# A change to a kernel

A Trainium2 kernel in Tile. Each change is traced through the code before it is run; then its result is given, and at the end why.

## The inputs

From the reference program:

~~~python
D_MODEL = 1024
BATCH = 1
SEQ = 512
DEPTH = 1
GLA_HEADS = 4
GLA_DK = 128
GLA_DV = 256
GLA_GATE_RANK = 16
GLA_TAU = 16.0
GLA_CHUNK = 64
NSA_HEADS = 8
NSA_GROUPS = 2
NSA_REP = NSA_HEADS // NSA_GROUPS
NSA_DH = 64
NSA_CMP_LEN = 32
NSA_CMP_STRIDE = 16
NSA_SLC_LEN = 64
NSA_N_SEL = 16
NSA_WINDOW = 512
NSA_Q_BLOCK = 128
D_FF = 2816
RMS_EPS = 1e-6
NEG = -1e30
GLA_QK_W = GLA_HEADS * GLA_DK
GLA_V_W = GLA_HEADS * GLA_DV
NSA_Q_W = NSA_HEADS * NSA_DH
NSA_KV_W = NSA_GROUPS * NSA_DH
NSA_GATE_W = NSA_HEADS * 3
IN_SPLITS = (GLA_QK_W, GLA_QK_W, GLA_V_W, GLA_V_W, GLA_GATE_RANK,
             NSA_Q_W, NSA_KV_W, NSA_KV_W, NSA_KV_W, NSA_KV_W, NSA_KV_W, NSA_KV_W,
             NSA_GATE_W, D_MODEL, D_MODEL)
IN_WIDTH = 4 * GLA_QK_W // 2 + 2 * GLA_V_W + GLA_GATE_RANK + NSA_Q_W + 6 * NSA_KV_W + NSA_GATE_W + 2 * D_MODEL
CHUNK = 64
MIX_WIDTH = D_MODEL
CONV_A_WIDTH = D_MODEL // 4
CONV_A_K = 3
CONV_B_WIDTH = D_MODEL // 4
CONV_B_K = 31
SB_HEAD_DIM = 64
def setup_inputs(seed=0):
    out = dict(first_inputs(seed))
    for name, value in second_inputs(seed + 1).items():
        if name != "x":
            out[name + "_2"] = value
    return out
def setup_inputs(seed=0):
    import zlib
    import numpy as np
    out = dict(_drawn_inputs(seed))
    spreads = {}
    factors = {'nsa_cmp_pe_k': 8.0,
     'g_attn_2': 4.689,
     'b_conv_b_2': 64.0,
     'ln_b_g_2': 64.0,
     'ln_b_b_2': 64.0,
     'g_ffn_2': 24.55,
     'g_final_2': 8.075}
    for name, (base, spread) in spreads.items():
        noise = np.random.default_rng([zlib.crc32(name.encode()), seed]).standard_normal(out[name].shape)
        drawn = base * np.exp(spread * noise) if base else spread * noise
        out[name] = jnp.asarray(drawn.astype(out[name].dtype))
    for name, factor in factors.items():
        out[name] = (out[name] * factor).astype(out[name].dtype)
    return out
~~~

## The kernel

This version passes the check below. Parts that the changes do not touch are left out, as marked.

~~~python
from contextlib import ExitStack
import concourse.bass as bass
import concourse.tile as tile
from concourse import mybir
from concourse._compat import with_exitstack
F32 = mybir.dt.float32
F32R = mybir.dt.float32r
BF16 = mybir.dt.bfloat16
I32 = mybir.dt.int32
AF = mybir.ActivationFunctionType
OP = mybir.AluOpType
AX = mybir.AxisListType
# ... lines 13 to 18 stand in the diff
    tc: tile.TileContext,
    x: bass.AP,
    norm_mix_pre: bass.AP,
# ... lines 22 to 24 left out
    w_in: bass.AP,
# ... lines 26 to 53 left out
):
    nc = tc.nc
    V, A, P = nc.vector, nc.scalar, nc.gpsimd
    mm = nc.tensor.matmul
# ... lines 58 to 60 left out
    w_in, gla_w_alpha2 = w_in[0], gla_w_alpha2[0]
    w_proj_gla, w_proj_nsa, w_out = w_proj_gla[0], w_proj_nsa[0], w_out[0]
    w_ffn_gate, w_ffn_up, w_ffn_down = w_ffn_gate[0], w_ffn_up[0], w_ffn_down[0]
    w_in_2, w_out_2, w_ff1_2, w_ff2_2 = w_in_2[0], w_out_2[0], w_ff1_2[0], w_ff2_2[0]
    H0, H1 = slice(0, 512), slice(512, 1024)
# ... lines 66 to 71 stand in the diff
    def load_x(t):
        xt = base.tile([128, 1024], F32, name="xt", tag=f"x{t}")
        nc.sync.dma_start(xt, x[t * 128:(t + 1) * 128, :])
        return xt
    def gain(src):
        g = base.tile([128, 1024], F32, name="gain", tag="gain", bufs=2)
# ... lines 78 to 97 stand in the diff
        hi = base.tile(shape, F32R, name="whi", tag="whi", bufs=4)
        lo = base.tile(shape, F32R, name="wlo", tag="wlo", bufs=4)
        A.copy(hi, st)
        lo_eng[0].tensor_tensor(out=lo, in0=st, in1=hi.bitcast(F32), op=OP.subtract)
        return hi, lo
    lo_eng = [V]
    def stage(shape):
        return base.tile(shape, F32, name="wst", tag="wst", bufs=4)
    def load(w, k0, kt, c0, n, step=1):
        st = stage([128, kt, n])
        if step == 1:
            nc.sync.dma_start(st, w[k0 * 128:(k0 + kt) * 128, c0:c0 + n].rearrange("(k p) c -> p k c", p=128))
        else:
            for i in range(kt):
                k = k0 + i * step
                nc.sync.dma_start(st[:, i], w[k * 128:(k + 1) * 128, c0:c0 + n])
        return split_w(st, [128, kt, n])
    def load_cols(w, c0, kt=8, n=128):
        return load(w, 0, kt, c0, n)
    def split_psum(hi, lo, src, scale=None):
        if scale is None:
            A.copy(hi, src)
            V.tensor_tensor(lo, src, hi.bitcast(F32), OP.subtract)
        else:
            A.activation(hi, src, AF.Copy, scale=scale)
            V.scalar_tensor_tensor(lo, src, scale, hi.bitcast(F32), OP.mult, OP.subtract)
    def proj_T(acc, w, hT, cols=slice(0, 128), ts=slice(0, 512)):
        wh, wl = w
        xh, xl = hT
        nk = wh.shape[1]
        for k in range(nk):
# ... lines 129 to 134 stand in the diff
            accs.append(ps(tag))
            ws.append(load_cols(w, c0))
            proj_T(accs[i], ws[i], hT, ts=slice(0, 256))
            if i in (0, 2):
                flush()
        for acc, w in zip(accs, ws):
            proj_T(acc, w, hT, ts=slice(256, 512))
        return accs
    def nat_mm(aT, acc, t, chunks, mid=lambda: None):
        s = slice(t * 128, (t + 1) * 128)
        seq = [(k, j, w) for ks, w in chunks for j, k in enumerate(ks)]
        for i, (k, j, (wh, wl)) in enumerate(seq):
            ah, al = aT(k)
            mm(acc, ah[:, s], wh[:, j, :], start=i == 0, stop=False)
            mm(acc, ah[:, s], wl[:, j, :], start=False, stop=False)
# ... lines 150 to 155 stand in the diff
    def nat_half(aT, w, ks, fin, half, c0=0):
        chunks = []
        for i in range(0, len(ks), 2):
            kk = ks[i:i + 2]
            chunks.append((kk, load(w, kk[0], len(kk), c0 + half * 512, 512, step=max(kk[-1] - kk[0], 1))))
        for t in range(4):
            acc = ps("mm", "nat")
            nat_mm(aT, acc, t, chunks, lambda: flush(2))
            fin(t, half, acc)
    def small(name, n=1, bufs=12):
        return base.tile([128, n], F32, name=name, tag=f"small{n}", bufs=bufs)
# ... lines 167 to 171 left out
        st[half] = sq
# ... lines 173 to 182 left out
    def new_hT():
        return (base.tile([128, 8, 512], F32R, name="hTh", tag="hTh"),
                base.tile([128, 8, 512], F32R, name="hTl", tag="hTl"))
    def norm_T(t, g, hT):
        xn = base.tile([128, 1024], F32, name="xn", tag="xn", bufs=2)
        st = {}
        for h in range(2):
            half_sq(X[t][:, HALF[h]], h, st)
        r = rstd2(st)
        for h in range(2):
            V.scalar_tensor_tensor(xn[:, HALF[h]], X[t][:, HALF[h]], r, g[:, HALF[h]], OP.mult, OP.mult)
        def to_hT():
            for h in range(2):
                tp = ps("pt", "tp").rearrange("p (k t) -> p k t", k=4)
                for k in range(4):
                    nc.tensor.transpose(tp[:, k, :], xn[:, (h * 4 + k) * 128:(h * 4 + k + 1) * 128], ident)
                s = (slice(None), slice(h * 4, h * 4 + 4), slice(t * 128, (t + 1) * 128))
                split_psum(hT[0][s], hT[1][s], tp)
        pending.append(to_hT)
    pending = []
    def flush(least=1):
        if len(pending) >= least:
            pending.pop(0)()
    def table(name):
        tc.keep_in_program_order(A.preload_act_table_set(name))
    OFF = dict(gq=0, gk=512, gv=1024, gr=2048, ga=3072, nq=3088, kc=3600, vc=3728, ks=3856,
               vs=3984, kw=4112, vw=4240, gate=4368, mg=4392, mn=5416)
# ... lines 210 to 218 stand in the diff
        def mk(name, dt=F32, shape=(128, 512), tag=None, bufs=1):
            return b.tile(list(shape), dt, name=name, tag=tag or name, bufs=bufs)
        return p, mk
    def close(p):
        p.__exit__(None, None, None)
    p1, to = pool("p1")
    VS = to("VS", F32R, (128, 4, 2, 2, 2, 64))
    VF = to("VF", shape=(128, 4, 64))
# ... lines 227 to 229 left out
    oN = to("oN", shape=(128, 4, 512))
    KC = to("KC", F32R, (128, 2, 2, 32))
    VCB = [to(f"vcb{g}", F32R, (128, 4, 2, 64)) for g in range(2)]
    P.memset(causal, 1)
# ... lines 234 to 247 stand in the diff
        V.tensor_copy(misc[:, t, :], acc[:, 256:NM])
# ... lines 249 to 254 stand in the diff
    nc.sync.dma_start(wa[0:16], gla_w_alpha2)
    nc.sync.dma_start(wa[16:17], gla_b_alpha)
    rst = tg("rst")
# ... lines 258 to 262 left out
    gng = to("gng", shape=(128, 2))
    nc.sync.dma_start(gng, gla_norm_g.rearrange("o (a p) -> p (o a)", p=128))
    vG = [base.tile([128, 1024], F32, name="vG", tag="gain" if t < 2 else "xn", bufs=2) for t in range(4)]
# ... lines 266 to 273 left out
    V.tensor_scalar(gates, gates, 1.0, 0.5, op0=OP.add, op1=OP.mult)
# ... lines 275 to 277 left out
    for hd in range(4):
# ... lines 279 to 283 left out
        A.activation(e, e, AF.Exp, scale=-1.0)
        A.activation(e, e, AF.Ln, bias=1.0)
        V.scalar_tensor_tensor(l, zp, 0.0, e, OP.min, OP.subtract)
        la.append(l)
    natural(hT_k, w_in, list(range(8)), fin_v, c0=OFF["gv"])
# ... lines 289 to 291 left out
        for k0 in (0, 4):
# ... lines 293 to 311 left out
        A.activation(eb, b, AF.Exp, scale=1.0 / 16)
        A.activation(enb, b, AF.Exp, scale=-1.0 / 16)
        V.tensor_tensor(ed.rearrange("p (c t) -> p c t", t=64), b3[:, :, 63:64].to_broadcast([128, 8, 64]), b3,
                        OP.subtract)
        A.activation(ed, ed, AF.Exp, scale=1.0 / 16)
# ... lines 317 to 348 left out
                o = ps("pt", "og")
# ... lines 350 to 368 left out
    for nm, s1, spe in (("k", nsa_cmp_w1_k, nsa_cmp_pe_k), ("v", nsa_cmp_w1_v, nsa_cmp_pe_v)):
# ... lines 370 to 373 left out
        pt = ps("pt", "pept")
# ... lines 375 to 386 left out
    def compress_in(nm):
        acc = ps()
        proj_T(acc, load_cols(w_in, OFF["kc" if nm == "k" else "vc"]), hT)
        Xc = to("Xc" + nm, shape=(128, 16, 2, 32), tag="SGp2" if nm == "k" else "SGp3")
        P.memset(Xc[:, :, :, 31:32], 0.0)
        for g in range(2):
            for a in range(2):
                src = acc[g * 64:(g + 1) * 64, :]
                src = bass.AP(tensor=src.tensor, offset=src.offset + a,
# ... lines 396 to 401 stand in the diff
               start=l == 0, stop=l == 15)
        th = tg("th", shape=(64, 64), bufs=2)
# ... lines 404 to 417 stand in the diff
            pv = ps("s", "pv")
            mm(pv[:, 0:64], hr.rearrange("p a n -> p (a n)"), w2v, start=True, stop=True)
# ... lines 420 to 432 stand in the diff
    P.iota(negd, pattern=[[1, 512]], base=-384, channel_multiplier=-1, allow_small_or_imprecise_dtypes=True)
    P.affine_select(out=negd, in_=negd, compare_op=OP.is_ge, fill=-BIG, base=384,
                    pattern=[[-1, 512]], channel_multiplier=1)
    PCT = [(tn(f"PCh{g}", F32R), tn(f"PCl{g}", F32R)) for g in range(2)]
    KH = {(br, g): tn(f"KH{br}{g}", F32R) for br in "sw" for g in range(2)}
    KL = {(br, g): tn(f"KL{br}{g}", F32R) for br in "sw" for g in range(2)}
    QSp = [base.tile([128, 2, 512], F32R, name="QSp", tag=f"x{i}") for i in range(4)]
    QS = [QSp[h // 2][:, h % 2] for h in range(8)]
    for i in range(4):
        acc = ps()
        proj_T(acc, load_cols(w_in, OFF["nq"] + i * 128), hT)
        for u in range(2):
            s, o = slice(u * 64, u * 64 + 64), slice(64 - u * 64, 128 - u * 64)
# ... lines 446 to 454 stand in the diff
            for u in range(2):
# ... lines 456 to 461 stand in the diff
    P.iota(negc, pattern=[[-128, 4], [16, 32]], base=31, channel_multiplier=-1,
           allow_small_or_imprecise_dtypes=True)
    P.affine_select(out=negc, in_=negc, compare_op=OP.is_ge, fill=-BIG, base=-31,
# ... lines 465 to 469 left out
    P.affine_select(out=valid, in_=valid, compare_op=OP.is_ge, fill=0.0, base=-31,
                    pattern=[[0, 1]], channel_multiplier=1)
    pct = [ps("pt", f"pct{g}") for g in range(2)]
    for j in range(4):
        sc = ps("s", "sc")
        s3 = sc.rearrange("p (h a n) -> p h a n", h=8, a=2)
# ... lines 476 to 481 stand in the diff
        V.tensor_tensor(tcx, tcx, s3[:, :, 0], OP.add)
        V.tensor_reduce(st[:, 0], tcx, axis=AX.X, op=OP.max)
        V.tensor_tensor(tcx, tcx, st[:, 0, :, None].to_broadcast([128, 8, 32]), OP.subtract)
        A.activation(tcx, tcx, AF.Exp)
        V.tensor_reduce(st[:, 1], tcx, axis=AX.X, op=OP.add)
        V.reciprocal(st[:, 2], st[:, 1])
        V.tensor_tensor(st[:, 2], st[:, 2], gview[:, j, :, 0], OP.mult)
        if j == 0:
            V.tensor_scalar(st[:, 2], st[:, 2], valid, None, op0=OP.mult)
        V.tensor_tensor(tcx, tcx, st[:, 2, :, None].to_broadcast([128, 8, 32]), OP.mult)
        for g in range(2):
            nc.tensor.transpose(pct[g][:, j * 128:(j + 1) * 128],
                                tcx[:, 4 * g:4 * g + 4, :].rearrange("p h n -> p (h n)"), ident)
    for g in range(2):
# ... lines 496 to 508 stand in the diff
            n = 128 * (j + 1)
            w = max(n, 256)
            sp = ps("s", "sp")
            q = QS[h][:, j * 128:(j + 1) * 128]
# ... lines 513 to 527 stand in the diff
            for j in range(b, 4):
                nc.tensor.transpose(pt[:, (j - b) * 128:(j - b + 1) * 128],
                                    tt[j][:, b * 128:(b + 1) * 128], ident)
            if b < 3:
# ... lines 532 to 578 stand in the diff
    ON = (t4("ONh", F32R, (128, 4, 512)), t4("ONl", F32R, (128, 4, 512)))
# ... lines 580 to 585 stand in the diff
            m = 2 * c + u
# ... lines 587 to 600 stand in the diff
        proj_T(acc, load_cols(w_proj_gla, m * 128), OG)
        V.scalar_tensor_tensor(SG[m], SG[m], 1.0, acc, OP.add, OP.mult)
        V.scalar_tensor_tensor(SG[m], SG[m], 0.5, SN[m], OP.mult, OP.add)
        mh, ml = t4(f"MXh{m}", F32R), t4(f"MXl{m}", F32R)
        A.activation(mh, SG[m], AF.Copy, scale=0.5)
        V.scalar_tensor_tensor(ml, SG[m], 0.5, mh.bitcast(F32), OP.mult, OP.subtract)
# ... lines 607 to 618 left out
    X = [load_x(t) for t in range(4)]
    hT = new_hT()
    g_ffn1 = gain(norm_ffn_pre)
    stat = [{} for _ in range(4)]
    def fin_mix(t, half, acc):
        post_norm_T(t, half, acc, [FX[t][:, 0], FX[t][:, 1]], g_post, g_ffn1, hT, stat[t], V)
# ... lines 625 to 630 stand in the diff
    V.tensor_copy(identb, ident)
    smask = tc3("smask", BF16, (128, 128))
    P.memset(smask, 0.0)
    P.affine_select(out=smask, in_=smask, compare_op=OP.is_gt, fill=-SBIG, base=0,
# ... lines 635 to 637 left out
    def conv_weights():
        for src, dst, k in ((w_conv_a_2, cwa, 3), (w_conv_b_2, cwb, 31)):
            cn = t2("cn", shape=(k, 256))
            nc.sync.dma_start(cn, src[0])
            for a in range(2):
                pt = ps("pt", "cwt")
# ... lines 644 to 646 left out
    for i, src in enumerate((b_conv_b_2, ln_b_g_2, ln_b_b_2)):
# ... lines 648 to 653 left out
    for gi, js in enumerate(groups):
# ... lines 655 to 657 left out
        for j in js:
            if gi == 0 and j < 2:
                ag, au = acc[2 * j], acc[2 * j + 1]
            else:
                ag, au = ps(), ps()
# ... lines 663 to 669 left out
            ah, al = t2("ah", F32R, bufs=10), t2("al", F32R, bufs=10)
            A.copy(ah, sg)
            V.tensor_tensor(al, sg, ah.bitcast(F32), OP.subtract)
            act[j] = (ah, al)
        last = gi == len(groups) - 1
        if last:
            hT = new_hT()
            g_next = gain(g_attn_2)
        def fin_ffn(t, half, acc, gi=gi, last=last):
            f = FA[t][:, HALF[half]]
            if gi == 0:
                A.copy(f, acc)
            else:
                V.tensor_tensor(f, f, acc, OP.add)
            if last:
                post_norm_T(t, half, f, [FA[t][:, H0], FA[t][:, H1]], g_post, g_next, hT, stat[t],
# ... lines 686 to 721 stand in the diff
            mm(z[:, 0:n], QF[i][r, j * 128:(j + 1) * 128], KF[i][r, 0:n], start=True, stop=False)
            mm(z[:, n - 128:n], identb, smask, start=False, stop=True)
            e = t3("sbe", bufs=3)
            L = t3("sbL", bufs=2)
            p = t3(f"sbP{j}", shape=(128, n), bufs=2)
            A.activation(e[:, 0:n], z[:, 0:n], AF.Abs)
            A.activation(e[:, 0:n], e[:, 0:n], AF.Exp, scale=-1.0)
            A.activation(e[:, 0:n], e[:, 0:n], AF.Ln, bias=1.0)
            V.scalar_tensor_tensor(L[:, 0:n], z[:, 0:n], 0.0, e[:, 0:n], OP.min, OP.subtract)
            V.tensor_tensor_scan(e[:, 0:n - 1][:, ::-1], z[:, 1:n][:, ::-1], L[:, 0:n - 1][:, ::-1], SBIG,
# ... lines 732 to 763 stand in the diff
        V.tensor_tensor(YL[k], src, YH[k].bitcast(F32), OP.subtract)
    cb = [t3(f"cb{a}") for a in range(2)]
    G = [t3(f"G{a}", shape=(128, 544)) for a in range(2)]
    def log_sigmoid(dst, src, e):
        A.activation(e, src, AF.Abs)
        A.activation(e, e, AF.Exp, scale=-1.0)
        A.activation(e, e, AF.Ln, bias=1.0)
        V.scalar_tensor_tensor(dst, src, 0.0, e, OP.min, OP.subtract)
    def sigmoid(src):
        th = t3("gth")
# ... lines 774 to 781 stand in the diff
    def conv_b(a, k):
        src = G[a][:, 2 + k:514 + k]
        if k == 0:
# ... lines 785 to 791 stand in the diff
            for a in range(2):
                nc.tensor.transpose(pt[:, a * 128:(a + 1) * 128], cb[a][:, t * 128:(t + 1) * 128], ident)
            st = t3("lst", bufs=2, shape=(128, 6))
            mv = t3("lmv", bufs=2, shape=(128, 2))
# ... lines 796 to 803 stand in the diff
                nc.tensor.transpose(yn[:, t * 128:(t + 1) * 128], ln[t][:, a * 128:(a + 1) * 128], ident)
            y = t3("lny", tag="gac")
            A.activation(y, yn, AF.Identity, scale=cvec[:, 1, a:a + 1], bias=cvec[:, 2, a:a + 1])
# ... lines 807 to 817 stand in the diff
        A.copy(c, pc)
        V.tensor_tensor(m[:, 32:544], c, ph, OP.mult)
        V.tensor_scalar(c, m[:, 30:542], cwa[:, a, 0:1], None, op0=OP.mult)
        V.scalar_tensor_tensor(c, m[:, 31:543], cwa[:, a, 1:2], c, OP.mult, OP.add)
        V.scalar_tensor_tensor(c, m[:, 32:544], cwa[:, a, 2:3], c, OP.mult, OP.add)
        V.tensor_tensor(c, c, pb, OP.mult)
        split_y(a, c)
    def fin_add(t, half, acc):
        V.tensor_tensor(X[t][:, HALF[half]], X[t][:, HALF[half]], acc, OP.add)
    taps = [(a, k) for a in range(2) for k in range(31)]
    def conv_taps(n):
        for _ in range(min(n, len(taps))):
            conv_b(*taps.pop(0))
    def yT(k):
        return YH[k], YL[k]
    accs = first_tiles([(w_in_2, 1280, "mm"), (w_in_2, 1792, "mm"), (w_in_2, 1024, "mm"), (w_in_2, 768, "s")])
# ... lines 834 to 862 stand in the diff
        fin_add(t, half, acc)
        if half:
            norm_T(t, g_next, hT)
# ... lines 866 to 871 stand in the diff
    xg = {}
    for gi in range(4):
        act = {}
        js = list(range(gi * 8, gi * 8 + 8))
        if gi == 0:
            first = first_tiles([(w_ff1_2, j * 128, "mm" if j < 3 else "s") for j in range(4)])
        for j in js:
# ... lines 879 to 886 left out
            ah, al = t4("ah", F32R, bufs=10), t4("al", F32R, bufs=10)
# ... lines 888 to 890 left out
        def fin_ff2(t, half, acc, gi=gi):
# ... lines 892 to 914 left out
def kernel(**inputs):
# ... lines 916 to 922 left out
    for name in _INS:
        a = _np.ascontiguousarray(inputs[name])
        arrays[f"in_{name}_dram"] = a
        args.append(nc.dram_tensor(f"in_{name}_dram", a.shape, _mybir.dt.from_np(a.dtype), kind="ExternalInput").ap())
    for i, (shape, dtype) in enumerate(_OUTS):
        dt = _mybir.dt.from_np(_np.dtype(dtype))
        args.append(nc.dram_tensor(f"out_{i}_dram", shape, dt, kind="ExternalOutput").ap())
# ... lines 930 to 934 left out
~~~

## The check

Each version is built for the chip and then run in the instruction-level simulator with its race detector on. The run must end, and the outputs must be finite and agree with the reference within bounds. A version can fail by a data race, a semaphore race, a deadlock, NaN or inf, wrong values, a read of memory that it has not written, or a refusal by the build. The simulator fills memory that was never written with NaN and refuses most reads of bytes that still belong to an earlier tile. Tile gives a tile its slot at its first write; tiles of one tag take their slots in the order in which the code first writes them, while other ready work may be reordered; a deadlock over slots is found when the kernel is built. The race detector takes semaphore waits and drains, with what follows from them, as order. Queue order serves between TensorE's matmuls and transposes, except in the row-tile case below; on another engine it does not order a compute instruction's write after an earlier compute instruction's read, whatever the distance. It also counts as data races, when nothing orders them, two engines on one PSUM bank and 32-partition quadrant, reads included; two matmuls from different row tiles of one tiling mode into one bank and quadrant; and two Pool instructions in which different Q7 cores both read or both write the same 16 partitions, the cores being counted from each operand's start partition. A wait on an engine's compute instruction covers its earlier compute instructions. Most reads of SBUF or PSUM bytes last written under another tensor's name are refused, padding included.

## Change 1, to the kernel above

~~~diff
--- before.py
+++ after.py
@@ -13,6 +13,7 @@
 PSUM = bass.MemoryType.PSUM
 BIG = 1.0e30
 SBIG = 2.0 ** 100
+DBG = {}
 @with_exitstack
 def kernel_body(
     ctx: ExitStack,
@@ -66,6 +67,9 @@
     HALF = (H0, H1)
     base = ctx.enter_context(tc.tile_pool(name="base", bufs=1))
     psum = ctx.enter_context(tc.tile_pool(name="psum", bufs=1, space=PSUM))
+    def tap(name, ap):
+        if name in DBG:
+            nc.sync.dma_start(DBG[name], ap)
     BANKS = dict(mm=3, s=2, pt=2, o=1)
     def ps(tag="mm", name="ps"):
         return psum.tile([128, 512], F32, name=name, tag=tag, bufs=BANKS[tag])
@@ -78,20 +82,17 @@
         nc.sync.dma_start(g, src.to_broadcast([128, 1024]))
         return g
     X = [load_x(0)]
-    grow = base.tile([1, 1024], F32, name="grow", tag="xn", bufs=2)
-    nc.sync.dma_start(grow, norm_mix_pre)
-    X += [load_x(t) for t in range(1, 4)]
-    row1 = base.tile([1, 128], F32, name="row1")
-    V.memset(row1, 1.0)
-    g_pre = base.tile([128, 1024], F32, name="gain", tag="gain", bufs=2)
-    for h in range(2):
-        gp = ps("pt", "gp")
-        mm(gp, row1, grow[:, HALF[h]], start=True, stop=True)
-        V.tensor_copy(g_pre[:, HALF[h]], gp)
+    g_pre = gain(norm_mix_pre)
+    X.append(load_x(1))
     ident = base.tile([128, 128], F32, name="ident")
     P.memset(ident, 0.0)
     P.affine_select(out=ident, in_=ident, compare_op=OP.not_equal, fill=1.0, base=0,
                     pattern=[[-1, 128]], channel_multiplier=1)
+    zero = base.tile([128, 512], BF16, name="zero", tag="wst", bufs=4)
+    V.memset(zero, 0.0)
+    warm = ps("s", "warm")
+    for _ in range(16):
+        mm(warm, zero[:, 0:128], zero, start=True, stop=True)
     nhalf = base.tile([128, 4], F32, name="nhalf")
     P.memset(nhalf, -0.5)
     def split_w(st, shape):
@@ -129,6 +130,15 @@
             mm(acc[:, ts], wh[:, k, cols], xh[:, k, ts], start=k == 0, stop=False)
             mm(acc[:, ts], wh[:, k, cols], xl[:, k, ts], start=False, stop=False)
             mm(acc[:, ts], wl[:, k, cols], xh[:, k, ts], start=False, stop=k == nk - 1)
+    def steps(gen, n=1):
+        for _ in range(n):
+            next(gen, None)
+    def k_steps(acc, w, hT):
+        for k in range(8):
+            mm(acc, w[0][:, k], hT[0][:, k], start=k == 0, stop=False)
+            mm(acc, w[0][:, k], hT[1][:, k], start=False, stop=False)
+            mm(acc, w[1][:, k], hT[0][:, k], start=False, stop=k == 7)
+            yield
     def first_tiles(tiles):
         accs, ws = [], []
         for i, (w, c0, tag) in enumerate(tiles):
@@ -150,6 +160,22 @@
             mm(acc, al[:, s], wh[:, j, :], start=False, stop=i == len(seq) - 1)
             if i == 1:
                 mid()
+    def nat_steps(aT, acc, t, chunks):
+        s = slice(t * 128, (t + 1) * 128)
+        seq = [(k, j, w) for ks, w in chunks for j, k in enumerate(ks)]
+        for i, (k, j, (wh, wl)) in enumerate(seq):
+            ah, al = aT(k)
+            mm(acc, ah[:, s], wh[:, j, :], start=i == 0, stop=False)
+            mm(acc, ah[:, s], wl[:, j, :], start=False, stop=False)
+            mm(acc, al[:, s], wh[:, j, :], start=False, stop=i == len(seq) - 1)
+            yield
+    def half_steps(aT, w, ks, fin, half):
+        chunks = [(ks[i:i + 2], load(w, ks[i], 2, half * 512, 512, step=ks[i + 1] - ks[i]))
+                  for i in range(0, len(ks), 2)]
+        for t in range(4):
+            acc = ps("mm", "nat")
+            yield from nat_steps(aT, acc, t, chunks)
+            fin(t, half, acc)
     def natural(aT, w, ks, fin, c0=0):
         for half in range(2):
             nat_half(aT, w, ks, fin, half, c0)
@@ -210,9 +236,6 @@
     hT = new_hT()
     def hT_k(k):
         return hT[0][:, k], hT[1][:, k]
-    for t in range(4):
-        norm_T(t, g_pre, hT)
-        flush()
     def pool(name):
         p = tc.tile_pool(name=name, bufs=1)
         b = p.__enter__()
@@ -234,14 +257,16 @@
     P.affine_select(out=causal, in_=causal, compare_op=OP.is_ge, fill=0, base=0,
                     pattern=[[1, 128]], channel_multiplier=-1)
     NM = 296
+    ks = ((0, 3), (3, 3), (6, 2))
     wm = []
-    for k0, kt in ((0, 3), (3, 3), (6, 2)):
+    for k0, kt in ks:
         st = stage([128, kt, NM])
+        rows = w_in[k0 * 128:(k0 + kt) * 128].rearrange("(k p) c -> p k c", p=128)
         for c0, n, src in ((0, 128, OFF["vs"]), (128, 128, OFF["vw"]), (256, 16, OFF["ga"]), (272, 24, OFF["gate"])):
-            nc.sync.dma_start(st[:, :, c0:c0 + n], w_in[k0 * 128:(k0 + kt) * 128, src:src + n]
-                              .rearrange("(k p) c -> p k c", p=128))
-        wm.append((list(range(k0, k0 + kt)), split_w(st, [128, kt, NM])))
-    for t in range(4):
+            nc.sync.dma_start(st[:, :, c0:c0 + n], rows[:, :, src:src + n])
+        wm.append(st)
+    X += [load_x(t) for t in (2, 3)]
+    def products(t):
         acc = ps("mm" if t < 3 else "s")
         nat_mm(hT_k, acc[:, 0:NM], t, wm)
         src = acc[:, 0:256].rearrange("p (b g d) -> p b g d", b=2, g=2)
@@ -249,6 +274,19 @@
         split_psum(VS[:, t, :, :, 0, :], VS[:, t, :, :, 1, :], src)
         if t == 3:
             A.copy(VF.rearrange("p a d -> p (a d)"), acc[:, 0:256])
+    norm_T(0, g_pre, hT)
+    flush()
+    wm = [(list(range(k0, k0 + kt)), split_w(st, [128, kt, NM])) for (k0, kt), st in zip(ks, wm)]
+    norm_T(1, g_pre, hT)
+    flush()
+    norm_T(2, g_pre, hT)
+    products(0)
+    norm_T(3, g_pre, hT)
+    flush()
+    products(1)
+    flush()
+    products(2)
+    products(3)
     pg, tg = pool("p1g")
     wa = tg("wa", shape=(17, 512), tag="kns")
     alrT = tg("alrT", shape=(17, 512), tag="gb")
@@ -396,6 +434,7 @@
                               ap=[list(src.ap[0]), [2, 16], [16, 31]])
                 V.tensor_tensor(Xc[a * 64:(a + 1) * 64, :, g, 0:31], src,
                                 pe[nm][a * 64:(a + 1) * 64, :, None].to_broadcast([64, 16, 31]), OP.add)
+        yield
         hp = ps("s", "hp")
         for l in range(16):
             mm(hp[0:64, 0:64], w1[nm][:, l, :], Xc[:, l].rearrange("p g n -> p (g n)"),
@@ -404,14 +443,17 @@
         A.activation(th, hp[0:64, 0:64], AF.Tanh, scale=0.5)
         V.scalar_tensor_tensor(th, th, 1.0, hp[0:64, 0:64], OP.add, OP.mult)
         V.tensor_scalar(th, th, 0.5, None, op0=OP.mult)
-        return th
+        compressed[nm] = th
+    compressed = {}
     def compress_k():
-        hid_k = compress_in("k")
+        yield from compress_in("k")
+        hid_k = compressed["k"]
         pk = ps("s", "pk")
         mm(pk[:, 0:64], w2k.rearrange("e a d -> e (a d)"), hid_k, start=True, stop=True)
         split_psum(KC[:, :, 0, :], KC[:, :, 1, :], pk[:, 0:64].rearrange("p (g n) -> p g n", g=2))
     def compress_v():
-        hid_v = compress_in("v")
+        yield from compress_in("v")
+        hid_v = compressed["v"]
         for g in range(2):
             hr = tg("hr", shape=(64, 4, 32), bufs=2)
             V.tensor_copy(hr, hid_v[:, None, g * 32:(g + 1) * 32].to_broadcast([64, 4, 32]))
@@ -420,13 +462,15 @@
             for a in range(4):
                 split_psum(VCB[g][:, a, 0, :], VCB[g][:, a, 1, :], pv[:, 0:64], scale=blk[:, a:a + 1])
     rGs = {}
+    comp = iter(())
     for hd in range(4):
         rGs[hd] = r_proj(hd)
+        for _ in comp:
+            pass
         gla_head(hd)
-        if hd == 1:
-            compress_k()
-        if hd == 2:
-            compress_v()
+        comp = compress_k() if hd == 1 else compress_v() if hd == 2 else iter(())
+        next(comp, None)
+    tap("oG", vG[1])
     close(pg)
     pn, tn = pool("p1n")
     negd = tn("negd")
@@ -446,9 +490,13 @@
             q = QS[2 * i + u]
             A.activation(q[s], acc[s], AF.Copy, scale=0.125)
             V.scalar_tensor_tensor(q[o], acc[s], 0.125, q[s].bitcast(F32), OP.mult, OP.subtract)
-    for br, nm in (("s", "ks"), ("w", "kw")):
+    def nsa_keys(br, nm):
         acc = ps()
-        proj_T(acc, load_cols(w_in, OFF[nm]), hT)
+        w = load_cols(w_in, OFF[nm])
+        for k in range(8):
+            for i, (a, b) in enumerate(((0, 0), (0, 1), (1, 0))):
+                mm(acc, w[a][:, k], hT[b][:, k], start=k + i == 0, stop=k == 7 and i == 2)
+                yield
         for g in range(2):
             s = slice(g * 64, g * 64 + 64)
             kh, kl = KH[br, g], KL[br, g]
@@ -456,6 +504,8 @@
                 A.copy(kh[u * 64:u * 64 + 64], acc[s])
             for u in range(2):
                 V.tensor_tensor(kl[u * 64:u * 64 + 64], acc[s], kh[s].bitcast(F32), OP.subtract)
+    steps(nsa_keys("s", "ks"), 25)
+    window_keys = nsa_keys("w", "kw")
     pb, tb = pool("p1b")
     biasc = tb("biasc", shape=(128, 4, 8, 32))
     negc = tb("negc", shape=(128, 4, 32))
@@ -476,6 +526,7 @@
         for h in range(8):
             mm(s3[:, h], QS[h][:, j * 128:(j + 1) * 128], KC[:, h // 4].rearrange("p a n -> p (a n)"),
                start=True, stop=True)
+            steps(window_keys)
         tcx = tb("tcx", shape=(128, 8, 32), bufs=4)
         st = tb("cst", shape=(128, 3, 8), bufs=4)
         V.tensor_tensor(tcx, s3[:, :, 1], biasc[:, j], OP.add)
@@ -496,13 +547,15 @@
         split_psum(PCT[g][0], PCT[g][1], pct[g])
     close(pb)
     SGp = [to("SGp", shape=(128, 2, 512), tag=f"SGp{i}") for i in range(4)]
-    SG = [SGp[m // 2][:, m % 2] for m in range(8)]
     pS, tS = pool("p1s")
     def pv_evac(o, dst, tmp):
         A.copy(tmp, o[64:128])
         V.tensor_tensor(dst, o[0:64], tmp, OP.add)
-    def nsa_branch(h, bi, br, bias, o):
-        g = h // 4
+    def nsa_scores(h, bi):
+        g, br = h // 4, "sw"[bi]
+        if bi == 0:
+            bias[0] = tS("bias")
+            A.activation(bias[0], negd, AF.Copy, scale=2.0 ** -(h + 1))
         st = tS("nst", shape=(128, 4, 4), bufs=4)
         tt = []
         for j in range(4):
@@ -513,15 +566,36 @@
             mm(sp[:, 0:w], q, KH[br, g][:, 0:w], start=True, stop=False)
             mm(sp[:, 0:w], q, KL[br, g][:, 0:w], start=False, stop=True)
             p = tS(f"P{j}", shape=(128, n), bufs=3)
-            V.tensor_tensor_reduce(out=p, in0=sp[:, 0:n], in1=bias[:, 384 - 128 * j:512], scale=1.0,
+            V.tensor_tensor_reduce(out=p, in0=sp[:, 0:n], in1=bias[0][:, 384 - 128 * j:512], scale=1.0,
                                    scalar=-3.0e38, op0=OP.add, op1=OP.max, accum_out=st[:, 0, j:j + 1])
             V.tensor_scalar(st[:, 1, j:j + 1], st[:, 0, j:j + 1], -1.0, None, op0=OP.mult)
             A.activation(p, p, AF.Exp, bias=st[:, 1, j:j + 1], accum_out=st[:, 2, j:j + 1])
             tt.append(p)
+            yield
         V.reciprocal(st[:, 3], st[:, 2])
         V.tensor_tensor(st[:, 3], st[:, 3], gview[:, :, h, 1 + bi], OP.mult)
-        for j in range(4):
+        for j in (3, 2, 1, 0):
             V.tensor_scalar(tt[j], tt[j], st[:, 3, j:j + 1], None, op0=OP.mult)
+        weights[h, bi] = tt
+        yield
+    def nsa_values(h, bi):
+        g = h // 4
+        tt = weights.pop((h, bi))
+        parts = []
+        def products():
+            b, rhs = parts.pop(0)
+            if b == 3:
+                if bi == 0:
+                    o[0] = ps("o", "o")
+                    lhs = VCB[g][:, h % 4].rearrange("p a d -> p (a d)")
+                    mm(o[0], lhs, PCT[g][0], start=True, stop=False)
+                    mm(o[0], lhs, PCT[g][1], start=False, stop=False)
+                mm(o[0][0:64, b * 128:512], VF[:, 2 * bi + g, :], rhs[0], start=False, stop=False)
+                return
+            lhs = VS[:, b, bi, g].rearrange("p a d -> p (a d)")
+            for i in range(2):
+                mm(o[0][:, b * 128:512], lhs, rhs[i][:, 0:512 - 128 * b], start=False,
+                   stop=bi == 1 and b == 0 and i == 1)
         for b in (3, 2, 1, 0):
             n = 512 - 128 * b
             pt = ps("pt", "pt")
@@ -532,47 +606,54 @@
                 ph = tS("PTh", F32R, bufs=2)
                 pl = tS("PTl", F32R, bufs=2)
                 split_psum(ph[:, 0:n], pl[:, 0:n], pt[:, 0:n])
-                lhs = VS[:, b, bi, g].rearrange("p a d -> p (a d)")
-                mm(o[:, b * 128:512], lhs, ph[:, 0:n], start=False, stop=False)
-                mm(o[:, b * 128:512], lhs, pl[:, 0:n], start=False, stop=bi == 1 and b == 0)
+                parts.append((b, (ph, pl)))
             else:
                 pf = tS("PTf", shape=(128, 128), bufs=2)
                 A.copy(pf, pt[:, 0:n])
-                mm(o[0:64, b * 128:512], VF[:, 2 * bi + g, :], pf, start=False, stop=False)
-    def nsa_head(h):
-        g = h // 4
-        bias = tS("bias")
-        A.activation(bias, negd, AF.Copy, scale=2.0 ** -(h + 1))
-        o = ps("o", "o")
-        lhs = VCB[g][:, h % 4].rearrange("p a d -> p (a d)")
-        mm(o, lhs, PCT[g][0], start=True, stop=False)
-        mm(o, lhs, PCT[g][1], start=False, stop=False)
-        for bi, br in enumerate("sw"):
-            nsa_branch(h, bi, br, bias, o)
-        i, u = h // 2, h % 2
-        pv_evac(o, oN[u * 64:u * 64 + 64, i], tS("pvt", shape=(64, 512)))
-    def merge_gate(nm, m, dst):
-        acc = ps()
-        proj_T(acc, load_cols(w_in, OFF[nm] + m * 128), hT)
-        A.activation(dst, acc, AF.Tanh, scale=0.5)
-    SN = []
-    def fill_gate(nm):
-        if nm == "mg":
-            m = next(mg)
-            merge_gate(nm, m, SG[m])
-            return
-        m = len(SN)
-        pair = SNp[-1] if m % 2 else base.tile([128, 2, 512], F32, name="SNp", tag=f"x{m // 2}")
-        SNp.append(pair)
-        SN.append(pair[:, m % 2])
-        merge_gate(nm, m, SN[m])
-    SNp, mg = [], iter(range(8))
-    for h, fill in enumerate(("mg mg", "mg mg", "mg mn", "mg mn", "mg mn", "mg mn", "mn", "mn")):
-        nsa_head(h)
-        for nm in fill.split():
-            fill_gate(nm)
-    fill_gate("mn")
-    fill_gate("mn")
+                parts.append((b, (pf,)))
+            yield
+            if b < 3:
+                products()
+            yield
+        products()
+        if bi:
+            i, u = h // 2, h % 2
+            pv_evac(o[0], oN[u * 64:u * 64 + 64, i], tS("pvt", shape=(64, 512)))
+        yield
+    bias, o, weights = [None], [None], {}
+    def merge_gates():
+        for nm in MERGE.split():
+            m = len(SG) if nm == "mg" else len(SN)
+            if nm == "mg":
+                dst = SGp[m // 2][:, m % 2]
+            else:
+                if m % 2 == 0:
+                    SNp.append(base.tile([128, 2, 512], F32, name="SNp", tag=f"x{m // 2}"))
+                dst = SNp[-1][:, m % 2]
+            (SG if nm == "mg" else SN).append(dst)
+            acc = ps()
+            w = load_cols(w_in, OFF[nm] + m * 128)
+            yield from k_steps(acc, w, hT)
+            A.activation(dst, acc, AF.Tanh, scale=0.5)
+    SG, SN, SNp = [], [], []
+    MERGE = "mg mg mg mn mn mg mg mn mn mg mg mn mn mg mn mn"
+    gates_left = merge_gates()
+    units = [(h, bi) for h in range(8) for bi in range(2)]
+    steps(nsa_scores(0, 0), 5)
+    for i, u in enumerate(units):
+        scores = nsa_scores(*units[i + 1]) if i < 15 else iter(())
+        values = nsa_values(*u)
+        for j in range(4):
+            steps(values)
+            steps(gates_left)
+            if j or i < 6:
+                steps(gates_left)
+            steps(scores)
+            steps(values)
+        steps(values)
+        steps(scores)
+    tap("oN", oN[:, 1])
+    steps(gates_left, 999)
     close(pS)
     close(pn)
     p4, t4 = pool("p1m")
@@ -580,6 +661,7 @@
     for i in range(4):
         A.copy(ON[0][:, i], oN[:, i])
         V.tensor_tensor(ON[1][:, i], oN[:, i], ON[0][:, i].bitcast(F32), OP.subtract)
+    OG = new_hT()
     for c in range(4):
         w = load_cols(w_proj_nsa, c * 256, kt=4, n=256)
         for u in range(2):
@@ -587,14 +669,10 @@
             acc = ps()
             proj_T(acc, w, ON, cols=slice(u * 128, (u + 1) * 128))
             V.scalar_tensor_tensor(SN[m], SN[m], 1.0, acc, OP.add, OP.mult)
-    OG = new_hT()
-    for hd in range(4):
-        for a in range(2):
             tp = ps("pt", "tp")
-            c = hd * 256 + a * 128
             for p in range(4):
-                nc.tensor.transpose(tp[:, p * 128:(p + 1) * 128], vG[p][:, c:c + 128], ident)
-            split_psum(OG[0][:, hd * 2 + a], OG[1][:, hd * 2 + a], tp, scale=gng[:, a:a + 1])
+                nc.tensor.transpose(tp[:, p * 128:(p + 1) * 128], vG[p][:, m * 128:(m + 1) * 128], ident)
+            split_psum(OG[0][:, m], OG[1][:, m], tp, scale=gng[:, u:u + 1])
     MXh, MXl = [], []
     for m in range(8):
         acc = ps()
@@ -625,6 +703,8 @@
     natural(lambda k: (MXh[k], MXl[k]), w_out, list(range(8)), fin_mix)
     close(p4)
     close(p1)
+    for t in range(4):
+        tap(f"x1_{t}", X[t])
     pc, tc3 = pool("pc")
     p2, t2 = pool("p2")
     identb = tc3("identb", BF16, (128, 128))
@@ -686,36 +766,42 @@
                             V if half else P)
         natural(lambda k, act=act: act[k], w_ffn_down, js, fin_ffn)
     close(p2)
+    for t in range(4):
+        tap(f"x2_{t}", X[t])
     p3, t3 = pool("p3")
     YH = [t3(f"YH{k}", F32R) for k in range(8)]
     YL = [t3(f"YL{k}", F32R) for k in range(8)]
     QF, KF = {}, {}
     VB = [base.tile([128, 8, 2, 64], F32R, name="VB", tag="gain" if t < 2 else "xn", bufs=2) for t in range(4)]
     VB3 = t3("VB3", shape=(128, 8, 64))
-    def proj_tile(w, c0):
-        acc = ps()
-        proj_T(acc, load_cols(w, c0), hT)
-        return acc
-    def pair_qk(i, accs=None):
-        acc = accs[0] if accs else proj_tile(w_in_2, 1280 + i * 128)
+    def tile_steps(accs, c0):
+        accs.append(ps())
+        yield from k_steps(accs[-1], load_cols(w_in_2, c0), hT)
+    def pair_qk(i, accs):
+        QF[i], KF[i] = t3("QF", bufs=2), t3("KF", bufs=2)
+        A.activation(QF[i], accs[0], AF.Copy, scale=0.125)
+        A.copy(KF[i], accs[1])
+    def pair_steps(i):
+        accs = []
+        yield from tile_steps(accs, 1280 + i * 128)
         QF[i] = t3("QF", bufs=2)
-        A.activation(QF[i], acc, AF.Copy, scale=0.125)
-        acc = accs[1] if accs else proj_tile(w_in_2, 1792 + i * 128)
+        A.activation(QF[i], accs[0], AF.Copy, scale=0.125)
+        yield from tile_steps(accs, 1792 + i * 128)
         KF[i] = t3("KF", bufs=2)
-        A.copy(KF[i], acc)
-    def v_proj():
+        A.copy(KF[i], accs[1])
+    def v_steps():
         chunks = [([k, k + 1], load(w_in_2, k, 2, 2304, 512)) for k in range(0, 8, 2)]
         for t in range(4):
             acc = ps()
-            nat_mm(hT_k, acc, t, chunks)
+            yield from nat_steps(hT_k, acc, t, chunks)
             src = acc.rearrange("p (h d) -> p h d", h=8)
             split_psum(VB[t][:, :, 0, :], VB[t][:, :, 1, :], src)
             if t == 3:
                 A.copy(VB3, src)
-    def sb_head(h):
+    def sb_scores(h):
         i, u = h // 2, h % 2
         r = slice(u * 64, u * 64 + 64)
-        pts = []
+        sticks[h] = []
         for j in range(4):
             n = 128 * (j + 1)
             z = ps("s", "z")
@@ -732,32 +818,50 @@
                                  OP.add, OP.subtract)
             P.memset(p[:, n - 1:n], 0.0)
             A.activation(p[:, 0:n - 1], e[:, 0:n - 1], AF.Exp, scale=-1.0)
-            pts.append(p)
+            sticks[h].append(p)
+            yield
+    def sb_values(h):
+        i, u = h // 2, h % 2
+        r = slice(u * 64, u * 64 + 64)
+        pts = sticks.pop(h)
         o = ps("o", "o")
+        parts = []
+        def products(b, ph, pl):
+            if b == 3:
+                mm(o[0:64, 384:512], VB3[:, h, :], ph, start=False, stop=False)
+                return
+            lhs = VB[b][:, h].rearrange("p a d -> p (a d)")
+            mm(o[:, b * 128:512], lhs, ph[:, 0:512 - 128 * b], start=b == 0, stop=False)
+            if b:
+                mm(o[:, b * 128:512], lhs, pl[:, 0:512 - 128 * b], start=False, stop=False)
         for b in range(4):
             n = 512 - 128 * b
             pt = ps("pt", "pt")
             for j in range(b, 4):
                 nc.tensor.transpose(pt[:, (j - b) * 128:(j - b + 1) * 128], pts[j][:, b * 128:(b + 1) * 128], ident)
             if b < 3:
-                ph, pl = t3("PTh", F32R, bufs=2), t3("PTl", F32R, tag="PTl0" if b == 0 else "PTl")
+                ph = t3("PTh", F32R, bufs=2)
+                pl = t3("PTl0", F32R) if b == 0 else t3("PTl", F32R, bufs=2)
                 split_psum(ph[:, 0:n], pl[:, 0:n], pt[:, 0:n])
-                lhs = VB[b][:, h].rearrange("p a d -> p (a d)")
-                mm(o[:, b * 128:512], lhs, ph[:, 0:n], start=b == 0, stop=False)
-                if b:
-                    mm(o[:, b * 128:512], lhs, pl[:, 0:n], start=False, stop=False)
-                else:
-                    pl0 = pl
+                parts.append((b, ph, pl))
+                pl0 = pl if b == 0 else pl0
             else:
                 pf = t3("PTf", shape=(128, 128))
                 A.copy(pf, pt[:, 0:n])
-                mm(o[0:64, b * 128:512], VB3[:, h, :], pf, start=False, stop=False)
+                parts.append((b, pf, None))
+            yield
+            if b:
+                products(*parts.pop(0))
+            yield
+        products(*parts.pop(0))
         mm(o, VB[0][:, h].rearrange("p a d -> p (a d)"), pl0, start=False, stop=True)
         if u == 0:
             sby[0] = t3("sby")
         pv_evac(o, sby[0][r], t3("pvt", shape=(64, 512)))
         if u:
             split_y(4 + i, sby[0])
+        yield
+    sticks = {}
     sby = [None]
     def split_y(k, src):
         A.copy(YH[k], src)
@@ -774,8 +878,13 @@
         log_sigmoid(th, src, th)
         A.activation(th, th, AF.Exp)
         return th
-    def glu(a, accs=None):
-        ag, av = accs or (proj_tile(w_in_2, 1024 + a * 128), proj_tile(w_in_2, 768 + a * 128))
+    def glu_steps(a):
+        accs = []
+        yield from tile_steps(accs, 1024 + a * 128)
+        yield from tile_steps(accs, 768 + a * 128)
+        glu(a, accs)
+    def glu(a, accs):
+        ag, av = accs
         P.memset(G[a][:, 0:32], 0.0)
         th = sigmoid(ag)
         V.tensor_tensor(G[a][:, 32:544], th, av, OP.mult)
@@ -785,7 +894,7 @@
             V.tensor_scalar(cb[a], src, cwb[:, a, 0:1], cvec[:, 0, a:a + 1], op0=OP.mult, op1=OP.add)
         else:
             V.scalar_tensor_tensor(cb[a], src, cwb[:, a, k:k + 1], cb[a], OP.mult, OP.add)
-    def ln_b():
+    def ln_steps():
         ln = []
         for t in range(4):
             pt = ps("pt", "lt")
@@ -796,8 +905,9 @@
             V.bn_stats(out=st, in_=pt[:, 0:256])
             V.bn_aggr(out=mv, in_=st)
             rs = rstd_of(mv[:, 1:2], 1, LN_EPS)
-            ln.append(t3("lnn", shape=(128, 256), bufs=4))
+            ln.append(G[t // 2][:, t % 2 * 256:t % 2 * 256 + 256])
             V.tensor_scalar(ln[t], pt[:, 0:256], mv[:, 0:1], rs, op0=OP.subtract, op1=OP.mult)
+            yield
         for a in range(2):
             yn = ps("s", "yn")
             for t in range(4):
@@ -807,11 +917,12 @@
             th = sigmoid(y)
             V.tensor_tensor(th, th, y, OP.mult)
             split_y(2 + a, th)
-    def gate_a(a):
-        pc, ph, pb = ps(), ps(), ps()
-        proj_T(pc, load_cols(w_in_2, 256 + a * 128), hT)
-        proj_T(ph, load_cols(w_in_2, 512 + a * 128), hT)
-        proj_T(pb, load_cols(w_in_2, a * 128), hT)
+            yield
+    def gate_steps(a):
+        accs = []
+        for c0 in (256, 512, 0):
+            yield from tile_steps(accs, c0 + a * 128)
+        pc, ph, pb = accs
         c = t3("gac")
         m = t3("gam", shape=(128, 544))
         P.memset(m[:, 0:32], 0.0)
@@ -834,29 +945,35 @@
     pair_qk(0, accs[:2])
     table("natural_log_exp_and_others")
     glu(0, accs[2:])
-    v_proj()
-    sb_head(0)
-    conv_taps(10)
-    glu(1)
-    sb_head(1)
-    conv_taps(12)
-    pair_qk(1)
-    sb_head(2)
-    conv_taps(12)
-    pair_qk(2)
-    sb_head(3)
-    conv_taps(14)
-    pair_qk(3)
-    sb_head(4)
-    conv_taps(14)
-    sb_head(5)
-    gate_a(0)
-    ln_b()
-    sb_head(6)
-    gate_a(1)
-    sb_head(7)
-    nat_half(yT, w_out_2, [4, 5, 0, 2], fin_add, 0)
-    nat_half(yT, w_out_2, [1, 3, 6, 7], fin_add, 0)
+    def sequence(*gens):
+        for g in gens:
+            yield from g
+    fill = sequence(v_steps(), pair_steps(1), glu_steps(1), pair_steps(2), pair_steps(3), gate_steps(0),
+                    gate_steps(1), half_steps(yT, w_out_2, [4, 5, 0, 1], fin_add, 0))
+    scores = sb_scores(0)
+    for j in range(4):
+        steps(scores)
+        steps(fill, 8)
+        conv_taps(2)
+    norm_b = ln_steps()
+    for h in range(8):
+        scores = sb_scores(h + 1) if h < 7 else iter(())
+        values = sb_values(h)
+        for j in range(4):
+            steps(values)
+            steps(fill, 2)
+            conv_taps(1)
+            if h == 6:
+                steps(norm_b, 2)
+            steps(scores)
+            steps(values)
+            steps(fill, 2)
+            conv_taps(2)
+        steps(values)
+    steps(fill, 999)
+    nat_half(yT, w_out_2, [2, 3, 6, 7], fin_add, 0)
+    for k in (0, 2, 4, 7):
+        tap(f"YH{k}", YH[k].bitcast(F32))
     hT = new_hT()
     g_next = gain(g_ffn_2)
     def fin_out2(t, half, acc):
@@ -866,6 +983,8 @@
     nat_half(yT, w_out_2, list(range(8)), fin_out2, 1)
     close(p3)
     close(pc)
+    for t in range(4):
+        tap(f"x3_{t}", X[t])
     p4, t4 = pool("p4")
     g_fin = gain(g_final_2.rearrange("(o n) -> o n", o=1))
     stat = [{} for _ in range(4)]
~~~

### Trace

1. Hunks in order.
- `DBG = {}`, `tap`: DBG is empty, so no DMA is emitted.
- Start: `g_pre = gain(...)`; `zero` (bf16, tag wst), `warm` (tag s), 16 matmuls; X[2], X[3] load later.
- Helpers `steps`, `k_steps`, `nat_steps`, `half_steps`.
- norm_T, flush and `products` interleaved; `split_w` of wm delayed (wst, whi, wlo, xn, pt, mm, s).
- compress_k/v become generators (mm, s, SGp2/3).
- `nsa_keys` generator; window keys stepped inside the `sc` loop.
- NSA split into scores and values, with `merge_gates` interleaved (s, pt, o, mm, P{j}, PTh/PTl, bias, x0..x3, SGp).
- OG transposes moved into the w_proj_nsa loop (hTh/hTl, pt).
- Layer 2: generators on mm, `sb_scores`/`sb_values`, `ln` placed in G, PTl bufs 2, new schedule, k lists [4,5,0,1] and [2,3,6,7].

2. Warm-up. `V.memset(zero)` writes before the matmuls read. Output is 512 fp32 columns, one bank, bf16 operands. Tag wst holds zero plus three wm stages, 4 of 4 slots. `warm` is released after its last matmul.

3. Start order. pending: norm_T(0), flush gives hT block 0; norm_T(1), flush block 1; norm_T(2); products(0) reads block 0; norm_T(3), flush block 2; products(1); flush block 3; products(2), products(3). Each read follows its block. xn bufs=2: xn2 takes xn0's slot (flushed), xn3 takes xn1's (flushed). `wm` is rebound before products(0), and the closure sees the new list.

4. Compress. compress_k starts after gla_head(1) and is drained after r_proj(2); compress_v starts after gla_head(2) and is drained after r_proj(3). Both finish before `close(pg)`. The acc readers are all traced before the `yield`. The bodies of r_proj and gla_head are left out.

5. nsa_keys. 24 yields; call 25 runs the copies, so `steps(..., 25)` completes "s". window_keys gets 4x8 = 32 steps; call 25 (j=3, h=0) writes KH/KL "w". It uses mm banks while `sc` uses s banks; start flags clear only their own bank.

6. NSA pipeline. scores: 4+1 yields, called 4+1 times. values: 8+1 yields, called 9 times. `weights[h, bi]` is set at the end of unit i-1, popped at the first step of unit i. `bias` (one slot): new bias for h+1 is written after all reads by scores(h,1), traced one unit earlier. P{j} bufs=3 with two sets live. In values, products pops b=3 during b=2, b=2 during b=1, b=1 during b=0, b=0 at the end. PTh allocations: b=2, b=1, b=0; the b=0 write needs b=2's slot, consumed during b=1. The group on `o` opens with start=True at b==3, bi==0 and stops at bi==1, b==0, i==1; pv_evac precedes the next head's `ps("o")`.

7. Gates against QSp. SNp on x{p} needs QSp[p] free; its last reader is scores(2p+1, 1), traced in unit 4p+2: units 2, 6, 10, 14. Gate steps per unit: 8 for i<6, 7 after. Gate g's activation runs at call 8(g+1)+1. MERGE positions of SN0, SN2, SN4, SN6: g=3, 7, 11, 14, calls 33, 65, 97, 121. Cumulative calls: 32 after unit 3; 48 after 5; 62 after 7; 90 after 11, 97 after 12; 118 after 15. So call 33 is unit 4, 65 unit 8, 97 unit 12, 121 in the final drain. Each follows its release. MERGE holds 8 mg and 8 mn.

8. OG. `new_hT()` comes after `steps(gates_left, 999)`, the last hT reads. Old column hd*256+a*128 equals m*128 with m=2c+u, and gng index a=u. Same values.

9. Layer 2 fill, call numbers. v_steps yields 1-32, pair1 33-48, glu1 49-64, pair2 65-80, pair3 81-96, gate0 97-120, gate1 121-144, half_steps 145-160. A tail runs on the next call. The pre-loop makes 32 calls; head h covers calls 33+16h to 48+16h.
- VB[3], VB3 at call 33 (h=0, j=0); VB3 is read at products(3), end of h=0. VB[0] was written at call 9.
- QF[1] call 41, KF[1] call 49 (h=1, j=0, first `steps(fill, 2)`), before `steps(scores)` of head 2.
- KF[2] call 81 (h=3, j=0), before scores(4). KF[3] call 97; scores(6) runs in h=5.
- QF[3] call 89 (h=3, j=2) needs QF[1]'s slot; last read by scores(3) in h=2. QF[2] call 73 needs QF[0], last read in h=0.
- YH[0] at call 121, YH[1] at call 145, the same call that starts half_steps. YH[4] end of h=1, YH[5] end of h=3.
- mm bufs=3: gate0 holds three; gate1's first ps follows gate0's tail in call 121.

10. conv taps against G[1]. `glu(1)` writes G[1] in the tail of glu_steps(1), call 65, which is h=2, j=0, first fill call. Taps: pre-loop 4x2 = 8; each head 4x3 = 12. After h=0: 20 popped. In h=1: j=0 pops indices 20-22, j=1 23-25, j=2 26-28, j=3 `conv_taps(1)` pops 29 and `conv_taps(2)` pops 30 and 31. `taps = [(a, k) for a in range(2) for k in range(31)]` puts (0,0)..(0,30) at indices 0-30, and (1,0) at index 31. So `conv_b(1, 0)` is traced at the end of h=1, after fill call 64. Is G[1] written by then? Call 64 is the last k step of the av tile; `glu(a, accs)` needs call 65. The read is `src = G[a][:, 2 + k:514 + k]`, G[1][:, 2:514]. `P.memset(G[a][:, 0:32], 0.0)` and `V.tensor_tensor(G[a][:, 32:544], ...)` are both inside glu, traced later. G is created as `t3(f"G{a}")` with no earlier write. The first access to G[1] in program order is therefore a read. Tile orders by trace order, so the later writes wait on this read rather than the reverse.

11. Recount of fill. first_tiles gives pair 0 and glu 0 outside fill. pair_steps(1): 8+8 yields, 33-48. glu_steps(1): 16 yields, 49-64. h=1 ends at 32+32 = 64. Tap count 8+12+12 = 32, indices 0-31. The count holds: one tap too early.

12. Remaining. Taps end in h=4 (62 popped), ln_steps runs in h=6 with 8 calls for 6 yields; `ln` slices G[0][0:256], [256:512], G[1] likewise, after the conv reads. YH[2], YH[3] are written in h=6, read in the second nat_half. sb_values: PTh b=2 needs b=0's slot, consumed during b=1; PTl0 is read at the end before the next head's write. k lists cover 0-7 once.

13. Weighing. The read of G[1][:, 2:514] before any write (steps 10-11) holds on every schedule. Those bytes were never written under G1's name: the pool's space was used by earlier pools, so the read meets either another tile's bytes or unwritten memory. How the builder treats a tile read before its first write, when it has no slot yet, is not shown; a build refusal is possible. The forecast is a refused read of memory not written, with NaN and a build refusal behind it.

Verdict before the run: it reads memory that it has not written, or goes out of bounds (chance of passing: 3 in 100).

### Result

The version read memory that it had not written, or went out of bounds.

~~~text
RuntimeError: Attempt to read data for sbuf tensor G1_7388 (id: 994) accessed memory that's potentially conflicting with
  - al_6892 (line 243, id: 905)
  - ah_6960 (line 243, id: 913)
~~~

## Trying a fix

Step 10 found this fault. G1_7388 (id 994) is its G[1], read before glu(1); al_6892 (id 905) and ah_6960 (id 913), both marked line 243, are the earlier tiles on those bytes, from the layer-1 FFN. Slowing the pre-loop taps supplies the missing margin.

~~~diff
--- before.py
+++ after.py
@@ -955,5 +955,5 @@
         steps(scores)
         steps(fill, 8)
-        conv_taps(2)
+        conv_taps(1)
     norm_b = ln_steps()
     for h in range(8):
~~~

The pre-loop now pops 4 taps, so 28 are gone after h=1 and 31 after h=2, j=0. Tap (1, 0) follows at j=1, after fill call 65 has written G[1]. The 62nd tap falls in h=4, j=3, still before ln_steps in h=6 reads cb and reuses G. No tile or space is added. What remains is a fault in the later part of layer 2 that the stopped run could not reach, above all in the normalisation or the output sums. Chance of passing: 87 in 100.

The patched version passed the check.

The run confirms the new pace: the read of `G[1]` is no longer refused, and the later part of layer 2, which the forecast doubted, passes; the patched version was not run on a chip. The patch cures the fault through trace order: it writes no wait by hand, but `conv_b(1, 0)` is now traced after the writes of `glu(1)`, so Tile orders the read after them. It gives up four early taps beside the pre-loop fill. `conv_taps` still has no guard, so a later change of pace could bring the read back.

## Why change 1 failed

The deciding rule comes from the check's description: most reads of SBUF or PSUM bytes last written under another tensor's name are refused, this one among them. Before the change, `glu(1)` was one straight call, made after only 10 taps, so its writes were traced well before `conv_b(1, 0)`. The code settles that a chip would be harmed: tap 0 initialises `cb[1]` from leftover bytes, and later taps add to it.

The trace in hindsight. Step 10 decided it, and step 11's recount holds. The result settles step 13's open doubt: the build accepted the early read, and the simulator refused it as another tile's bytes, not as NaN. Step 4 rested on the left-out bodies of `r_proj` and `gla_head` and said so. The trace named no second fault, and the patched version showed none.

To carry over. When straight-line calls become generators advanced by counted `steps`, number the calls: code after the last `yield` runs one call later. Check that each separately paced consumer, such as `conv_taps`, is traced after the call that first writes its input tile.
